# A change to a kernel

A Trainium2 kernel in Tile. Each change is traced through the code before it is run; then its result is given, and at the end why.

## The inputs

From the reference program:

~~~python
D_MODEL = 1024
BATCH = 1
SEQ = 1024
DEPTH = 1
N_META = 16
CHUNK = 64
PAD_FRONT = CHUNK - N_META
N_BRANCH = 3
BRANCH_WIDTH = D_MODEL
NORM_EPS = 1e-6
DT_MIN = 0.001
DT_MAX = 0.1
SSD_HEAD_DIM = 64
SSD_HEADS = BRANCH_WIDTH // SSD_HEAD_DIM
SSD_WIDTH = SSD_HEADS * SSD_HEAD_DIM
SSD_GROUPS = 2
SSD_STATE = 128
SSD_CONV = 4
SSD_XBC = SSD_WIDTH + 2 * SSD_GROUPS * SSD_STATE
SC_WIDTH = BRANCH_WIDTH
SC_CONV = 3
DN_HEAD_DIM = 128
DN_HEADS = BRANCH_WIDTH // DN_HEAD_DIM
DN_WIDTH = DN_HEADS * DN_HEAD_DIM
DN_CONV = 4
IN_SIZES = (
    SSD_WIDTH,
    SSD_XBC,
    SSD_HEADS,
    SC_WIDTH,
    SC_WIDTH,
    SC_WIDTH,
    SC_WIDTH,
    3 * DN_WIDTH,
    DN_WIDTH,
    DN_HEADS,
    DN_HEADS,
    N_BRANCH * D_MODEL,
)
IN_WIDTH = sum(IN_SIZES)
kernel_name = "hybrid_ssd_shortconv_gdn_block"
_first_inputs = setup_inputs
_narrow_inputs = setup_inputs
~~~

The reference program's inputs, by name, type and shape:

~~~text
x: float32 [1, 1024, 1024]
meta_tokens: float32 [16, 1024]
norm_pre: float32 [1, 1024]
norm_post: float32 [1, 1024]
w_in: float32 [1, 1024, 13856]
ssd_conv_w: float32 [1, 4, 1536]
ssd_conv_b: float32 [1, 1536]
ssd_dt_bias: float32 [1, 16]
ssd_a_log: float32 [1, 16]
ssd_d: float32 [1, 16]
ssd_norm: float32 [1, 1024]
sc_conv_w: float32 [1, 3, 1024]
dn_conv_w: float32 [1, 4, 3072]
dn_dt_bias: float32 [1, 8]
dn_a_log: float32 [1, 8]
dn_norm: float32 [1, 128]
w_branch: float32 [1, 3, 1024, 1024]
w_out: float32 [1, 1024, 1024]
~~~

## The kernel

This version passes the check below. Parts that the changes do not touch are left out, as marked.

~~~python
from contextlib import ExitStack
import concourse.bass as bass
import concourse.tile as tile
from concourse import mybir
from concourse.masks import make_identity
from concourse._compat import with_exitstack
F32 = mybir.dt.float32
F32R = mybir.dt.float32r
F16 = mybir.dt.float16
AF = mybir.ActivationFunctionType
ALU = mybir.AluOpType
PSUM = bass.MemoryType.PSUM
DRAM = bass.MemoryType.DRAM
P = 128
D = 1024
KT = D // P
SEQ = 1024
META = 16
TK = META + SEQ
HALO = 4
XO, XW = 48, 1088
HALF = 512
EPS = 1e-6
NCH = 1 + SEQ // P
C_SZ, C_SX, C_SB, C_SC, C_DT = 0, 1024, 2048, 2304, 2560
C_CB, C_CC, C_CH, C_CG = 2576, 3600, 4624, 5648
C_Q, C_K, C_V, C_DZ = 6672, 7696, 8720, 9744
C_DB, C_DA, C_G = 10768, 10776, 10784
SSD_H, DN_H = 16, 8
NDEC = SSD_H + DN_H
NSM = NDEC + DN_H
LEVELS = 7
PS_DENSE, PS_MIX = 3, 4
ORDER = (2, 1, 0)
HK = KT // 2
GAPS = {"sm": 1.0, 8: 2.3, 7: 2.0, 6: 1.75, 5: 1.45, "s0": 2.0, "sd": 2.4, "sx": 2.0, "sg": 2.0, "sl": 2.6}
class Block:
    def __init__(self, i, l, n, t0, c0):
        self.i, self.l, self.n, self.t0, self.c0 = i, l, n, t0, c0
        self.w = l * n
        self.toks = slice(t0, t0 + l * n)
        self.outs = slice(t0 - META, t0 - META + l * n)
        self.chunks = slice(c0, c0 + n)
        self.levels = l.bit_length() - 1
    def tok(self, j):
        return slice(self.t0 + j * self.l, self.t0 + (j + 1) * self.l)
    def out(self, j):
        return slice(self.t0 - META + j * self.l, self.t0 - META + (j + 1) * self.l)
    def col(self, j):
        return slice(j * self.l, (j + 1) * self.l)
    def split(self, ap):
        return ap.rearrange("p (c f) -> p c f", c=self.n)
# ... lines 53 to 55 left out
BLOCKS = (B0, B1, B2)
BIG = (B1, B2)
def three(t0):
    n = TK - t0
    b = n // 6 * 2
    return [(t0, n - 2 * b), (t0 + n - 2 * b, b), (t0 + n - b, b)]
TWO = [(META, HALF), (META + HALF, HALF)]
# ... lines 63 to 68 left out
):
    nc = tc.nc
    V, A, GP, PE, DMA = nc.vector, nc.scalar, nc.gpsimd, nc.tensor, nc.sync
    w_in, w_branch, w_out = w_in[0], w_branch[0], w_out[0]
    x, out = x[0], out[0]
    def hand_pool(name, bufs=1, **kw):
        st = ExitStack()
        return st.enter_context(tc.tile_pool(name=name, bufs=bufs, reuse_waits="tile", **kw)), st
    pers = ctx.enter_context(tc.tile_pool(name="pers", bufs=1))
# ... lines 78 to 81 left out
    dram = ctx.enter_context(tc.tile_pool(name="dram", bufs=1, space=DRAM))
    def mt(name):
        return psm.tile([P, 512], F32, tag="m", name=name)
    y_sd = [dram.tile([P, SEQ], F32, name=f"y_sd{i}") for i in range(KT)]
    cum_d = dram.tile([NDEC, TK], F32, name="cum_d")
    OPS = ("11", "n21", "t2", "t3", "t1", "t4", "22")
    opd = {s: {o: dram.tile([P, HK, HALF], F32, name=f"{s}_{o}") for o in OPS}
           for s in ("x", "dn", "sc", "sd", "wo")}
    conv = {(i, j): dram.tile([P, HK, HALF], F32, name=f"conv{i}{j}") for i in range(2) for j in range(2)}
    def quarters(s, i, j):
        return [opd[s][n] for n in {(0, 0): ("11",), (0, 1): ("t1", "t3"), (1, 0): ("n21",), (1, 1): ("22",)}[i, j]]
    def background(eng, *args, **kw):
        tc.keep_in_program_order(eng.dma_start(*args, **kw))
    def sums(s, straight=None):
        o = dict(opd[s], **(straight or {}))
        for dst, a, b in (("t1", None, "11"), ("t3", None, "22"), ("t2", "t1", "22"), ("t4", "t2", "n21")):
            if a:
                background(GP, o[dst], o[a])
                yield 0
            background(GP, o[dst], o[b], accum_op=ALU.add, max_dma_last_dim=2048)
            yield 0
    rin_d = [dram.tile([1, SEQ], F32, name=f"rin_d{g}") for g in range(2)]
    ident = pers.tile([P, P], F32, name="ident")
    make_identity(nc, ident)
    eps = pers.tile([P, 1], F32, name="eps")
    V.memset(eps, EPS)
    warm = pers.tile([P, 1], F32, name="warm")
    A.activation(warm, eps, AF.Sqrt)
    snw = pers.tile([P, KT], F32, name="snw")
    nsnw = pers.tile([P, KT], F32, name="nsnw")
    xh, xl = (xp.tile([P, KT, XW], F32R, name=n, align_bytes=256)[:, :, XO:XO + TK] for n in ("xh", "xl"))
    jobs, raws, splits = [], {}, {}
    def load_raw(i):
        if i < len(jobs) and i not in raws:
            raw = wp.tile([P, KT, P], F32, tag="wraw", name=f"raw{i}")
            DMA.dma_start(raw, jobs[i][0].rearrange("(k p) f -> p k f", p=P))
            raws[i] = raw
    def split(i):
        if i < len(jobs) and i not in splits:
            load_raw(i)
            w = wp.tile([P, 2, KT, P], F32R, tag="w", name=f"w{i}")
            wh, wl = w[:, 0], w[:, 1]
            A.copy(wh, raws[i])
            V.tensor_tensor(wl, raws[i], wh.bitcast(F32), ALU.subtract)
            splits[i] = (wh, wl)
    def run_jobs(i0, i1):
        for i in range(i0, i1):
            split(i)
            load_raw(i + 1)
            w = splits.pop(i)
            for n, cost in enumerate(jobs[i][1](w)):
                if n == 10:
                    split(i + 1)
                    load_raw(i + 2)
                yield cost
    def dense(w, rh, rl, groups, use, m=P, name="d"):
        wh, wl = w
        for gi, (c0, n) in enumerate(groups):
            ps = psd.tile([P, 512], F32, tag="d", name=f"{name}{gi}")
# ... lines 141 to 149 left out
            yield 3 * n
    def weave(mix, n_dense, gap):
        i0 = weave.done
        weave.done = i0 + n_dense
# ... lines 154 to 163 left out
        for _ in stream:
# ... lines 165 to 168 left out
    gain = pool.tile([P, D], F32, name="gain", tag="sca", bufs=1)
    ntile = (TK + P - 1) // P
    def norm_load(i):
        n = min(P, TK - i * P)
        xt = pool.tile([P, D], F32, name=f"xt{i}", tag="tm", bufs=3)
        if i == 0:
            DMA.dma_start(xt[META:], x[0:P - META, :])
            DMA.dma_start(xt[:META], meta)
            GP.dma_start(gain, norm_pre.broadcast_to([P, D]))
        else:
            DMA.dma_start(xt[:n], x[i * P - META:i * P - META + n, :])
        return xt, n
    def norm_tile(i, xt, n):
        sq = pool.tile([P, D], F32, name=f"sq{i}", tag="zT", bufs=2)
        rs = pool.tile([P, 1], F32, name=f"rs{i}", tag="rs", bufs=3)
# ... lines 184 to 199 left out
    identh = cst.tile([P, P], F16, name="identh")
    tri = cst.tile([P, P], F32, name="tri")
    masks = cst.tile([P, LEVELS, P], F16, name="masks")
    cols = cst.tile([P, 256], F32, name="cols")
    dcol = cst.tile([P, KT], F32, name="dcol")
    cmean = cst.tile([P, P], F32, name="cmean")
    cmeanr = cst.tile([P, P], F32R, name="cmeanr")
    eps2 = cst.tile([P, 1], F32, name="eps2")
    ndnw = cst.tile([P, 1], F32, name="ndnw")
    def constants():
# ... lines 210 to 213 left out
        GP.affine_select(out=tri, in_=tri, pattern=[[1, P]], compare_op=ALU.is_ge, fill=0.0, base=0,
                         channel_multiplier=-1)
        V.tensor_copy(identh, ident)
        for n in range(LEVELS):
            m = 1 << n
            nb = P // (2 * m)
            mk0 = pool.tile([P, P], F32, tag="R", name=f"mk{n}", bufs=2)
# ... lines 221 to 230 left out
        rows0 = pool.tile([P, P], F32, tag="vn", name="rows0", bufs=2)
        rows1 = pool.tile([P, P], F32, tag="vn", name="rows1", bufs=2)
# ... lines 233 to 250 left out
    def dn_cw(k, t):
        c = k * 24 + t
        return cols[:, c:c + 1]
    def sc_cw(k, t):
        c = 96 + k * 8 + t
        return cols[:, c:c + 1]
    def sd_cw(k, t):
        c = 128 + k * 12 + t
        return cols[:, c:c + 1]
    def sd_cb(t):
        return cols[:, 176 + t:177 + t]
    dnw = cols[:, 196:197]
    dt_tm = cst.tile([P, NCH, SSD_H], F32, name="dt_tm")
    beta = cst.tile([P, NCH, DN_H], F32, name="beta")
    nbeta = cst.tile([P, NCH, DN_H], F32, name="nbeta")
    ncum = cst.tile([P, NCH, NDEC], F32, name="ncum")
    necum = cst.tile([P, NCH, NDEC], F32, name="necum")
    edec = cst.tile([P, NCH, NDEC], F32, name="edec")
    etot = cst.tile([P, NCH, NDEC], F32, name="etot")
    sm_parts = {}
    def scalars_load():
        wraw = pool.tile([P, KT, NSM], F32, name="smw", tag="AH128", bufs=2)
        for c0, o0, n in ((C_DT, 0, SSD_H), (C_DA, SSD_H, DN_H), (C_DB, NDEC, DN_H)):
            DMA.dma_start(wraw[:, :, o0:o0 + n], w_in[:, c0:c0 + n].rearrange("(k p) f -> p k f", p=P))
        bias = pool.tile([P, NSM], F32, name="smbias", tag="S", bufs=2)
# ... lines 276 to 278 left out
        alog = pool.tile([P, NDEC], F32, name="alog", tag="S", bufs=2)
        DMA.dma_start(alog[:, 0:SSD_H], ssd_a_log.broadcast_to([P, SSD_H]))
        DMA.dma_start(alog[:, SSD_H:NDEC], dn_a_log.broadcast_to([P, DN_H]))
        swa = pool.tile([P, KT, 2, NSM], F32R, name="swa", tag="XU128", bufs=2)
        swb = pool.tile([P, KT, 2, NSM], F32R, name="swb", tag="XU128", bufs=2)
# ... lines 284 to 287 left out
        sp = pool.tile([2 * NSM, TK], F32, name="sproj", tag="vT", bufs=1)
        add2 = pool.tile([2 * NSM, NSM], F32, name="add2", tag="vn", bufs=2)
        V.tensor_tensor(add2, ident[:2 * NSM, 0:NSM], ident[:2 * NSM, NSM:2 * NSM], ALU.add)
        sm_parts.update(bias=bias, alog=alog, sp=sp, add2=add2)
        def products():
            for gi, (c0, n) in enumerate(three(0)):
                o = psd.tile([P, 512], F32, tag="d", name=f"sm{gi}")[:2 * NSM, :n]
                for k in range(KT):
                    PE.matmul(o, lhsT=swa[:, k].rearrange("p a f -> p (a f)"), rhs=xh[:, k, c0:c0 + n],
                              start=k == 0, stop=False)
                    PE.matmul(o, lhsT=swb[:, k].rearrange("p a f -> p (a f)"), rhs=xl[:, k, c0:c0 + n],
                              start=False, stop=k == KT - 1)
                    if k < KT - 1:
                        yield 2 * n
                A.copy(sp[:, c0:c0 + n], o)
                yield 2 * n
        return products()
    def scalars():
        bias, alog, sp, add2 = (sm_parts[n] for n in ("bias", "alog", "sp", "add2"))
        def t(name, tag, dt=F32):
            return pool.tile([P, NCH, NDEC], dt, name=name, tag=tag + "128", bufs=2)
        ps = mt("smt")
# ... lines 310 to 313 left out
        v = pool.tile([P, NCH, NSM], F32, name="smv", tag="F128", bufs=2)
# ... lines 315 to 322 left out
        ea = pool.tile([P, NDEC], F32, name="smea", tag="vn", bufs=2)
        A.activation(e, vd, AF.Abs)
        A.activation(e, e, AF.Exp, scale=-1.0)
# ... lines 326 to 365 left out
    def big(name, tag, bufs, n=TK):
        return pool.tile([P, n], F32, name=name, tag=tag, bufs=bufs)
    def tmp(name, n=TK + HALO):
        return pool.tile([P, n], F32, name=name, tag="t", bufs=5)
    def tmaj(name):
        return pool.tile([P, NCH, P], F32, name=name, tag="tm", bufs=3)
    def sq_mat(b, name, tag, bufs, dt=F32):
        return pool.tile([b.l, b.n, b.l], dt, name=f"{name}_{b.i}", tag=f"{tag}{b.l}", bufs=bufs)
    def conv_job(cw, dst, t0, name, bias=None):
        def go(w):
            raw = tmp(name + "raw")
# ... lines 377 to 391 left out
        return go
    def act_job(dst, name, fn=AF.Silu):
        def go(w):
            yield from dense(w, xh, xl, TWO,
                             lambda o, c0, n: A.activation(dst[:, c0 - META:c0 - META + n], o, fn), name=name)
        return go
    def lazy(col, fn):
        jobs.append((w_in[:, col:col + P], fn))
    def cum_row(hd, name):
        r = tmp(name)
        DMA.dma_start(r[:, :TK], cum_d[hd:hd + 1, :].broadcast_to([P, TK]))
        return r
    def decay(row, hd, b, name):
        f = sq_mat(b, name, "F", 2)
        V.tensor_tensor(f, b.split(row[:b.l, b.toks]), ncum[:b.l, b.chunks, hd:hd + 1].broadcast_to([b.l, b.n, b.l]),
                        ALU.add)
        GP.affine_select(out=f, in_=f, pattern=[[0, b.n], [1, b.l]], compare_op=ALU.is_ge, fill=-30000.0, base=0,
                         channel_multiplier=-1)
        A.activation(f, f, AF.Exp)
        return f
    def to_tm(src, b, name, t0=0):
        ps = mt(f"{name}{b.i}")
        for j in range(b.n):
            tk = b.tok(j)
            PE.transpose(ps[:b.l, j * P:(j + 1) * P], src[:, tk.start - t0:tk.stop - t0], ident)
        return ps[:b.l, :b.n * P].rearrange("p (c f) -> p c f", f=P)
    def dn_jobs(h, tiles):
        n = f"dn{h}"
        def k(w):
            kq = tiles["kq"] = pool.tile([P, 2, TK], F32, name=n + "kq", tag="kq", bufs=2)
            tiles["k"], tiles["q"] = kq[:, 0, :], kq[:, 1, META:]
            yield from conv_job(lambda i: dn_cw(i, 8 + h), tiles["k"], 0, n + "k")(w)
        def q(w):
            yield from conv_job(lambda i: dn_cw(i, h), tiles["q"], META, n + "q")(w)
        def z(w):
            tiles["z"] = big(n + "z", "zT", 2, SEQ)
            yield from act_job(tiles["z"], n + "z")(w)
        def v(w):
            tiles["v"] = big(n + "v", "vT", 1)
            yield from conv_job(lambda i: dn_cw(i, 16 + h), tiles["v"], 0, n + "v")(w)
        lazy(C_K + h * P, k)
        lazy(C_Q + h * P, q)
        lazy(C_DZ + h * P, z)
        lazy(C_V + h * P, v)
    def dn_mix(h, tiles):
        qT, kT, vT, zT = (tiles[c] for c in "qkvz")
# ... lines 438 to 443 left out
        rn = pool.tile([P, NCH], F32, name=n + "rn", tag="rn", bufs=2)
# ... lines 445 to 453 left out
        A.activation(rn, rn, AF.Sqrt, bias=eps)
# ... lines 455 to 471 left out
        PT, Y, AH, AL, XU = {}, {}, {}, {}, {}
        def idb(b):
            return identh[:b.l, None, :b.l].broadcast_to([b.l, b.n, b.l])
        for b in BLOCKS:
# ... lines 476 to 499 left out
            XU[b] = pool.tile([b.l, 2 * b.w + b.l], F16, name=f"{n}XU{b.i}", tag=f"XU{b.l}", bufs=2)
            yield 1500
        def U(b):
            return b.split(XU[b][:, 0:b.w])
        def X(b):
            return b.split(XU[b][:, b.w:2 * b.w])
        def parity(ap, m, odd):
            return ap.rearrange("p (q h i) -> p q h i", h=2, i=m)[:, :, odd, :]
        def both(b, m):
            pair = XU[b][:, 0:2 * (b.w + m)].rearrange("p (u r) -> p u r", u=2)[:, :, 0:b.w]
            return pair.rearrange("p u (q h i) -> p u q h i", h=2, i=m)[:, :, :, 0, :]
        def masked(b, lv):
            c = sq_mat(b, f"{n}C{lv}", "C", 4, F16)
            V.tensor_tensor(c, AH[b], masks[:b.l, lv:lv + 1, :b.l].broadcast_to([b.l, b.n, b.l]), ALU.mult)
            return c
        C = {b: masked(b, 0) for b in BLOCKS}
# ... lines 516 to 523 left out
        for lv in range(1, LEVELS):
            m = 1 << lv
            todo = [b for b in BLOCKS if lv < b.levels]
            Z = {}
# ... lines 528 to 554 left out
        E = {}
# ... lines 556 to 575 left out
        S = None
        tail = []
        for b in BLOCKS:
            po = None if b is B0 else psm.tile([P, 512], F32, tag="o", name=f"{n}o{b.i}", bufs=1)
            for j in range(b.n):
                c = b.c0 + j
                if S is None:
                    R = vtm[:b.l, c, :]
                else:
                    pks = mt(f"{n}ks{c}")
                    PE.matmul(pks[:b.l, :P], lhsT=kT[:, b.tok(j)], rhs=S, start=True, stop=True)
                    R = pool.tile([P, P], F32, name=f"{n}R{c}", tag="R", bufs=2)
                    V.scalar_tensor_tensor(R, pks[:, :P], necum[:, c, hd:hd + 1], vtm[:, c, :], ALU.mult, ALU.add)
                    yield 1000
                pvn = mt(f"{n}pn{c}")
                PE.matmul(pvn[:b.l, :P], lhsT=Y[b][:, j, :], rhs=R, start=True, stop=True)
                vn = pool.tile([P, P], F32, name=f"{n}vn{c}", tag="vn", bufs=2)
                A.mul(vn[:b.l], pvn[:b.l, :P], beta[:b.l, c, h:h + 1])
                yield 1000
                Sn = None
                if c < NCH - 1:
                    psu = mt(f"{n}su{c}")
                    PE.matmul(psu[:, :P], lhsT=kd[:b.l, c, :], rhs=vn[:b.l], start=True, stop=True)
                    Sn = pool.tile([P, P], F32, name=f"{n}S{c}", tag="S", bufs=2)
                    if S is None:
# ... lines 601 to 603 left out
                if b is not B0:
                    oo = po[:, j * P:(j + 1) * P]
                    PE.matmul(oo, lhsT=S, rhs=ec[:, b.out(j)], start=True, stop=False)
                    PE.matmul(oo, lhsT=vn, rhs=PT[b][:, j, :], start=False, stop=True)
                S = Sn
                yield 1000
            if b is B0:
                continue
            osq = pool.tile([P, HALF], F32, name=f"{n}osq{b.i}", tag="An128", bufs=2)
            A.activation(osq, po, AF.Square)
            GP.tensor_tensor(osq, osq, qT[:, b.outs], ALU.add)
            oh = pool.tile([P, HALF], F32R, name=f"{n}oh{b.i}", tag="PT128", bufs=2)
            A.copy(oh, osq)
            ol = pool.tile([P, HALF], F32R, name=f"{n}ol{b.i}", tag="ol", bufs=2)
            GP.tensor_tensor(ol, osq, oh.bitcast(F32), ALU.subtract)
            V.scalar_tensor_tensor(zT[:, b.outs], po, dnw if h // HK == b.i - 1 else ndnw, zT[:, b.outs],
                                   ALU.mult, ALU.mult)
            tail.append((b, osq, oh, ol))
        yield 4500
        for b, osq, oh, ol in tail:
            pm = mt(f"{n}ms{b.i}")
            PE.matmul(pm, lhsT=cmeanr, rhs=oh, start=True, stop=False)
            PE.matmul(pm, lhsT=cmeanr, rhs=ol, start=False, stop=True)
            A.activation(osq, pm, AF.Sqrt, bias=eps2)
            V.reciprocal(osq, osq)
            V.tensor_tensor(zT[:, b.outs], zT[:, b.outs], osq, ALU.mult)
            yield 1500
        for j in range(2):
            for dst in quarters("dn", h // HK, j):
                DMA.dma_start(dst[:, h % HK, :], zT[:, j * HALF:(j + 1) * HALF])
    def sc_jobs(t):
        n = f"sc{t}"
        tl = {}
        h0 = META - 2
        def c(w):
            tl["c"] = tmp(n + "c")
            yield from dense(w, xh, xl, three(h0), lambda o, c0, m: A.copy(tl["c"][:, c0:c0 + m], o), name=n + "c")
        def hh(w):
            ch = tl["c"]
            yield from dense(w, xh, xl, three(h0),
                             lambda o, c0, m: V.tensor_tensor(ch[:, c0:c0 + m], o, ch[:, c0:c0 + m], ALU.mult),
                             name=n + "h")
            acc = tl["a"] = big(n + "a", "sca", 1, SEQ)
            V.tensor_scalar(acc, ch[:, h0:h0 + SEQ], sc_cw(0, t), None, ALU.mult)
            for k in range(1, 3):
                V.scalar_tensor_tensor(acc, ch[:, h0 + k:h0 + k + SEQ], sc_cw(k, t), acc, ALU.mult, ALU.add)
            for j in range(2):
                (GP if t == KT - 1 else DMA).dma_start(conv[t // HK, j][:, t % HK, :], acc[:, j * HALF:(j + 1) * HALF])
        return (C_CC + t * P, c), (C_CH + t * P, hh)
    pairs = {}
    def pair(i):
        if i not in pairs:
            pairs[i] = pool.tile([P, 2, TK], F32, name=f"pair{i}", tag="kq", bufs=2)
        return pairs[i]
    def sdg_jobs(g, grp):
        n = f"sg{g}"
        def bj(w):
            grp["B"] = big(n + "B", "vT", 1)
            yield from conv_job(lambda i: sd_cw(i, 8 + g), grp["B"], 0, n + "B", sd_cb(8 + g))(w)
        def cj(w):
            grp["C"] = pair(g)[:, 0, :]
            yield from conv_job(lambda i: sd_cw(i, 10 + g), grp["C"], META, n + "C", sd_cb(10 + g))(w)
        lazy(C_SB + g * P, bj)
        lazy(C_SC + g * P, cj)
    def sd_jobs(t, tiles):
        n = f"sd{t}"
        def xj(w):
            tiles["x"] = pair(t % 2)[:, 1, :]
            yield from conv_job(lambda i: sd_cw(i, t), tiles["x"], 0, n + "x", sd_cb(t))(w)
        def zj(w):
            tiles["z"] = big(n + "z", "zT", 2, SEQ)
            tiles["r"] = [cum_row(2 * t + a, f"{n}r{a}") for a in range(2)]
            yield from act_job(tiles["z"], n + "z")(w)
        lazy(C_SX + t * P, xj)
        lazy(C_SZ + t * P, zj)
    def sdg_mix(g, grp):
        n = f"sg{g}"
        BT, CT = grp["B"], grp["C"]
        Btm = grp["Btm"] = tmaj(n + "Btm")
        cb = grp["cb"] = {}
        for b in BLOCKS:
            pb = to_tm(BT, b, n + "pb")
            A.copy(Btm[:b.l, b.chunks, :], pb)
            yield 1000
            if b is B0:
                continue
            pc = mt(f"{n}cb{b.i}")
            for j in range(b.n):
                PE.matmul(pc[:, b.col(j)], lhsT=BT[:, b.tok(j)], rhs=CT[:, b.out(j)], start=True, stop=True)
            cb[b] = sq_mat(b, n + "cb", "An", 2)
            A.copy(cb[b], b.split(pc))
            yield 750
    def sd_mix(t, grp, tiles):
        CT, Btm, cb = grp["C"], grp["Btm"], grp["cb"]
        xT, zT = tiles["x"], tiles["z"]
        n = f"sm{t}"
        h0 = 2 * t
        if t % 4 == 0:
            grp["sqa"] = {b: pool.tile([P, b.w], F32, name=f"sqa{t}_{b.i}", tag="Y128", bufs=2) for b in BIG}
        sqa = grp["sqa"]
        rows = tiles["r"]
        ec = rows[0][:, META:TK]
        xd, xw = tmaj(n + "xd"), tmaj(n + "xw")
        def per_head(src, b):
            return src[:b.l, b.chunks, h0:h0 + 2].unsqueeze(3).broadcast_to([b.l, b.n, 2, 64])
        def heads(ap):
            return ap.rearrange("p c (a b) -> p c a b", a=2)
        H = {b: pool.tile([P, b.n, P], F32, name=f"{n}H{b.i}", tag="XU128", bufs=2) for b in BIG}
        for b in BLOCKS:
# ... lines 713 to 716 left out
            yield 800 if b is B0 else 1600
            psu = mt(f"{n}su{b.i}")
            for j in range(b.n):
                c = b.c0 + j
                if c == NCH - 1:
                    continue
                PE.matmul(psu[:, j * P:(j + 1) * P], lhsT=Btm[:b.l, c, :], rhs=xw[:b.l, c, :], start=True, stop=True)
            for j in range(b.n):
                c = b.c0 + j
                if c == NCH - 1:
                    continue
# ... lines 728 to 730 left out
                else:
                    for a in range(2):
                        sl = slice(a * 64, (a + 1) * 64)
                        V.scalar_tensor_tensor(Hn[:, sl], H[b][:, j, sl], etot[:, c, h0 + a:h0 + a + 1],
                                               psu[:, j * P + a * 64:j * P + (a + 1) * 64], ALU.mult, ALU.add)
            if b is not B0:
                G = []
                for a in range(2):
                    f = decay(rows[a], h0 + a, b, f"{n}F{a}")
                    A.activation(ec[a * 64:(a + 1) * 64, b.outs], rows[a][a * 64:(a + 1) * 64, b.toks], AF.Exp)
                    V.tensor_tensor(f, f, cb[b], ALU.mult)
                    G.append(f)
                    yield 2600
                po = psm.tile([P, 512], F32, tag="o", name=f"{n}o{b.i}", bufs=1)
                for j in range(b.n):
                    PE.matmul(po[:, b.col(j)], lhsT=H[b][:, j, :], rhs=CT[:, b.out(j)], start=True, stop=True)
            if b is B0:
                continue
            pdg = mt(f"{n}dg{b.i}")
            for j in range(b.n):
                for a in range(2):
                    sl = slice(a * 64, (a + 1) * 64)
                    PE.matmul(pdg[sl, b.col(j)], lhsT=xd[:, b.c0 + j, sl], rhs=G[a][:, j, :], start=True, stop=True)
            V.tensor_tensor(ec[:, b.outs], po, ec[:, b.outs], ALU.mult)
            V.scalar_tensor_tensor(xT[:, b.toks], xT[:, b.toks], dcol[:, t:t + 1], pdg, ALU.mult, ALU.add)
            V.tensor_tensor(xT[:, b.toks], xT[:, b.toks], ec[:, b.outs], ALU.add)
            V.tensor_tensor(zT[:, b.outs], xT[:, b.toks], zT[:, b.outs], ALU.mult)
            yield 600
        A.dma_start(y_sd[t], zT)
        for b in BIG:
            if t % 4 == 0:
                A.activation(sqa[b], zT[:, b.outs], AF.Square)
            else:
                sq = pool.tile([P, b.w], F32, name=f"{n}sq{b.i}", tag="PT128", bufs=2)
                A.activation(sq, zT[:, b.outs], AF.Square)
                V.tensor_tensor(sqa[b], sqa[b], sq, ALU.add)
        if t % 4 == 3:
            yield 3000
            for b in BIG:
                ps = mt(f"{n}ms{b.i}")
                sh = pool.tile([P, b.w], F32R, name=f"{n}sh{b.i}", tag="PT128", bufs=2)
                A.copy(sh, sqa[b])
                sl = pool.tile([P, b.w], F32R, name=f"{n}sl{b.i}", tag="ol", bufs=2)
                V.tensor_tensor(sl, sqa[b], sh.bitcast(F32), ALU.subtract)
                PE.matmul(ps, lhsT=cmeanr, rhs=sh, start=True, stop=False)
                PE.matmul(ps, lhsT=cmeanr, rhs=sl, start=False, stop=True)
                A.activation(sqa[b], ps, AF.Sqrt, bias=eps, scale=P / 512)
                V.reciprocal(sqa[b][0:1, :], sqa[b][0:1, :])
                A.dma_start(rin_d[t // 4][:, b.outs], sqa[b][0:1, :])
    def right_x():
        for i in range(2):
            for j in range(2):
                ts = slice(META + j * HALF, META + (j + 1) * HALF)
                for u in range(2):
                    ks = slice(i * HK + 2 * u, i * HK + 2 * u + 2)
                    t = tmp(f"xr{i}{j}{u}")[:, :SEQ].rearrange("p (k t) -> p k t", k=2)
                    h, l = xh[:, ks, ts].bitcast(F32), xl[:, ks, ts].bitcast(F32)
                    if i == j:
                        V.tensor_tensor(t, h, l, ALU.add)
                    else:
                        V.scalar_tensor_tensor(t, h, -1.0, l, ALU.mult, ALU.subtract)
                    for dst in quarters("x", i, j):
                        background(A, dst[:, 2 * u:2 * u + 2, :], t)
                    yield 0
    def turns(*gens):
        gens = list(gens)
        while gens:
            for g in list(gens):
                if next(g, None) is None:
                    gens.remove(g)
                else:
                    yield 0
    wo_straight = {n: w_out[i * HALF:(i + 1) * HALF, i * HALF:(i + 1) * HALF].rearrange("(k p) f -> p k f", p=P)
                   for i, n in enumerate(("11", "22"))}
    def right_wo():
        for i in range(2):
            for u in range(2):
                rows = w_out[(i * HK + 2 * u) * P:(i * HK + 2 * u + 2) * P, (1 - i) * HALF:(2 - i) * HALF]
                t = tmp(f"won{i}{u}")[:, :SEQ].rearrange("p (k t) -> p k t", k=2)
                background(DMA, t, rows.rearrange("(k p) f -> p k f", p=P))
                yield 0
                A.mul(t, t, -1.0)
                for dst in quarters("wo", i, 1 - i):
                    background(A, dst[:, 2 * u:2 * u + 2, :], t)
                yield 0
    dnt = [{} for _ in range(DN_H)]
    sdt = [{} for _ in range(KT)]
    grps = [{}, {}]
    plan = []
    def slot(kind, mix, *fns):
        n0 = len(jobs)
        for f in fns:
            f()
        plan.append((kind, mix, len(jobs) - n0))
    def chain(*gens):
        for g in gens:
            yield from g()
    sc = iter([f for t in range(KT) for f in sc_jobs(t)])
    def sc_next(n):
        for _ in range(n):
            lazy(*next(sc))
    def beside(main, side, every):
        for n, want in enumerate(main()):
            yield want
            if n % every == every - 1:
                next(side, None)
    pause = lambda n: (0 for _ in range(n))
    early = (lambda: (yield from chain(right_x, lambda: turns(sums("x"), right_wo()),
                                       lambda: turns(sums("wo", wo_straight), pause(6)))))()
    late = sums("dn")
    slot("dn", None, lambda: dn_jobs(0, dnt[0]))
    for h, n in enumerate((2, 2, 2, 2, 2, 2, 1, 1)):
        fs = [lambda h=h: dn_jobs(h + 1, dnt[h + 1])] if h < DN_H - 1 else [
            lambda: sdg_jobs(0, grps[0]), lambda: sd_jobs(0, sdt[0])]
        slot(4 + n, lambda h=h: beside(lambda: dn_mix(h, dnt[h]), early, 9), *fs, lambda n=n: sc_next(n))
    for t in range(KT):
        g = t // 4
        gens = ([lambda g=g: sdg_mix(g, grps[g])] if t % 4 == 0 else []) + [
            lambda t=t, g=g: sd_mix(t, grps[g], sdt[t])]
        mix = lambda gens=gens: beside(lambda: chain(*gens), late, 9)
        fs = []
        if t == 3:
            fs.append(lambda: sdg_jobs(1, grps[1]))
        fs.append((lambda t=t: sd_jobs(t + 1, sdt[t + 1])) if t < KT - 1 else lambda: sc_next(2))
        kind = {0: "s0", 3: "sx", 4: "sg", KT - 1: "sl"}.get(t, "sd")
        slot(kind, mix, *fs)
    tiles0 = [norm_load(i) for i in range(3)]
    smd = scalars_load()
    load_raw(0)
    first = run_jobs(0, 1)
    def take(gen, n):
        for _ in range(n):
            next(gen, None)
    for i in range(ntile):
        norm_tile(i, *tiles0[i])
        if i + 3 < ntile:
            tiles0.append(norm_load(i + 3))
        if i in (2, 5, 8):
            take(smd, KT)
            take(first, KT)
        if i == 7:
            constants()
    for _ in first:
        pass
    weave.done = 1
    plan[0] = ("sm", scalars(), plan[0][2] - 1)
    for kind, mix, n in plan:
        weave(mix() if callable(mix) else mix, n, GAPS[kind])
    wk_st.close()
    cst_st.close()
# ... lines 881 to 883 left out
    c1 = ctx.enter_context(tc.tile_pool(name="c1", bufs=1, reuse_waits="tile"))
    psc = ctx.enter_context(tc.tile_pool(name="psc", bufs=2, space=PSUM, reuse_waits="tile"))
    c2 = []
    PAIRS = 4
    SUB, ADD = ALU.subtract, ALU.add
    def block(tag):
        return c1.tile([P, HK, HALF], F32, name=tag + "_", tag=tag)
    spare = {}
    def ring(tag, shape, dt, bufs=4):
        spare[tag] = [c1.tile(list(shape), dt, name=f"{tag}_{n}", tag=tag, bufs=bufs) for n in range(bufs)]
    def take_tile(tag, shape, dt, name, bufs=4):
        return spare[tag].pop(0) if spare.get(tag) else c1.tile(list(shape), dt, name=name, tag=tag, bufs=bufs)
    def bank(tag):
        return psc.tile([P, 2, HALF], F32, tag=tag, name="p" + tag)
    def cols_of(src, c0=0):
        def load(t, i, j):
            DMA.dma_start(t, src[i * HALF:(i + 1) * HALF, c0 + j * HALF:c0 + (j + 1) * HALF].rearrange(
                "(k p) f -> p k f", p=P))
        return load
    groups = []
    merged, gate = {}, {}
    class Group:
        def __init__(self, kind, b):
            self.n, self.kind, self.b = len(groups), kind, b
            self.blk, self.raw, self.t, self.w, self.ps, self.st = {}, {}, {}, {}, {}, {}
            self.wsrc = {"g": cols_of(w_in, C_G + b * D), "b": cols_of(w_branch[b]), "cg": cols_of(w_in, C_CG),
                         "cb": cols_of(w_in, C_CB)}.get(kind)
            self.ops = opd[("sd", "sc", "dn")[b] if kind == "b" else "x"]
            if kind == "o":
                self.ops = dict(opd["wo"], **wo_straight)
        def load(self, *tags):
            for tag in tags:
                i, j = int(tag[1]) - 1, int(tag[2]) - 1
                if self.kind == "o":
                    self.blk[tag] = merged[j, i]
                else:
                    if self.n or tag not in self.blk:
                        self.blk[tag] = block(tag)
                    self.wsrc(self.blk[tag], j, i)
    POST = ("cg", "cb")
    for b in ORDER:
        for kind in "gb":
            groups.append(Group(kind, b))
        if b == ORDER[0]:
            for kind in POST:
                groups.append(Group(kind, 0))
    groups.append(Group("o", 0))
    last = len(groups) - 1
    def wk(t, u):
        return t[:, :, u * 256:(u + 1) * 256]
    NEG = (1, 4, 5)
    BANK = "yzyyzyz"
    LEFT = ("a11", "a12", "s2", "a21", "a11", "a22", "a12")
    def from_stream(g, ph):
        return g.n == 0 and ph < 2
    def t_load(g, ph):
        if from_stream(g, ph):
            return
        for u in range(2):
            t = g.raw[ph, u] = take_tile("tr", (P, 2, HALF), F32, f"tr{g.n}_{ph}{u}")
            DMA.dma_start(t, g.ops[OPS[ph]][:, 2 * u:2 * u + 2, :])
    def t_prep(g, ph, u):
        if from_stream(g, ph):
            ks, ts = slice(ph * HK + 2 * u, ph * HK + 2 * u + 2), slice(META, META + HALF)
            g.t[ph, u] = xh[:, ks, ts], xl[:, ks, ts]
            return
        h = take_tile("th", (P, 2, HALF), F32R, f"th{g.n}_{ph}{u}")
        l = c1.tile([P, 2, HALF], F32R, name=f"tl{g.n}_{ph}{u}", tag="tl", bufs=4)
        src = g.raw.pop((ph, u))
        A.copy(h, src)
        V.tensor_tensor(l, src, h.bitcast(F32), SUB)
        g.t[ph, u] = h, l
    def w_prep(g, ph, u):
        k = g.blk
        if ph == 2:
            if u == 0 and g.n:
                k["s2"] = block("s2")
            V.tensor_tensor(wk(k["s2"], u), wk(k["a22"], u), wk(k["a21"], u), SUB)
        src = wk(k[LEFT[ph]], u)
        w = c1.tile([P, 2, HK, 256], F32R, name=f"w{g.n}_{ph}{u}", tag="w", bufs=3)
        if ph in NEG and not from_stream(g, ph):
            A.mul(w[:, 0], src, -1.0)
            V.scalar_tensor_tensor(w[:, 1], src, -1.0, w[:, 0].bitcast(F32), ALU.mult, SUB)
        else:
            A.copy(w[:, 0], src)
            V.tensor_tensor(w[:, 1], src, w[:, 0].bitcast(F32), SUB)
        g.w[ph, u] = w
    def left_sum(g, dst, x, y, op):
        k = g.blk
        for u in range(2):
            V.tensor_tensor(wk(k[dst], u), wk(k[x], u), wk(k[y], u), op)
    def product(g, ph, q):
        u = q // 2
        fresh = ph in (0, 4) or (g.n, ph) == (0, 1)
        if fresh and q % 2 == 0:
            g.ps[BANK[ph], u] = bank(BANK[ph])
        o = g.ps[BANK[ph], u][:, q % 2, :]
        w = g.w[ph, u]
        cs = slice((q % 2) * P, (q % 2 + 1) * P)
        for k in range(HK):
            th, tl = g.t[ph, k // 2]
            r1, r2 = th[:, k % 2, :], tl[:, k % 2, :]
            PE.matmul(o, lhsT=w[:, 0, k, cs], rhs=r1, start=fresh and k == 0, stop=False, skip_group_check=not fresh)
            PE.matmul(o, lhsT=w[:, 0, k, cs], rhs=r2, start=False, stop=False, skip_group_check=not fresh)
            PE.matmul(o, lhsT=w[:, 1, k, cs], rhs=r1, start=False, stop=k == HK - 1, skip_group_check=not fresh)
    def passing(g, ph, u):
        if ph == 0 and g.n:
            g.ps["z", u] = bank("z")
            A.copy(g.ps["z", u], g.ps["y", u])
        elif ph in (0, 2, 3):
            t = g.st[ph, u] = c1.tile([P, 2, HALF], F32, tag=f"u{ph or 3}", name=f"u{ph}_{g.n}{u}", bufs=2)
            A.copy(t, g.ps["y", u])
    def quarter_tile(store, name, i, j):
        if (i, j) not in store:
            store[i, j] = c2[0].tile([P, HK, HALF], F32, name=f"{name}{i}{j}", tag=f"{name}{i}{j}")
        return store[i, j]
    def finish(g, i, j, u):
        t = g.ps["y" if (i, j) == (1, 0) else "z", u]
        part = {(0, 0): None if g.n else 0, (1, 1): 3, (0, 1): 2}.get((i, j))
        if part is not None:
            k = g.st.pop((part, u))
            V.tensor_tensor(k, t, k, ADD)
            t = k
        qs = slice(2 * u, 2 * u + 2)
        if g.kind == "g":
            if u == 0:
                gate.pop((i, j), None)
            A.activation(quarter_tile(gate, "gt", i, j)[:, qs, :], t, AF.Sigmoid)
        elif g.kind == "cg":
            A.activation(t, t, AF.Silu)
            cv = gate[i, j][:, qs, :]
            V.tensor_tensor(cv, t, cv, ALU.mult)
        elif g.kind == "cb":
            cv = gate[i, j][:, qs, :]
            V.scalar_tensor_tensor(cv, t, 1.0 if i == j else -1.0, cv, ALU.mult, ALU.mult)
            for dst in quarters("sc", i, j):
                GP.dma_start(dst[:, qs, :], cv)
        elif g.kind == "b":
            gt, m = gate[i, j][:, qs, :], quarter_tile(merged, "mg", i, j)[:, qs, :]
# ... lines 1023 to 1034 left out
    def out_setup():
        fin["gpost"] = c1.tile([P, D], F32, name="gpost", tag="gpost", bufs=2)
        DMA.dma_start(fin["gpost"], norm_post.broadcast_to([P, D]))
        fin["ss"] = c1.tile([P, SEQ // P, 4], F32, name="oss", tag="oss")
        fin["junk"] = c1.tile([P, HALF], F32, name="ojunk", tag="rin")
    def residual(tag, t0):
        xr = block(tag).rearrange("p k f -> p (k f)")
        for v in range(2):
            t = t0 + v
            fin["x", t] = xr[:, v * D:(v + 1) * D]
            DMA.dma_start(fin["x", t], x[t * P:(t + 1) * P, :])
    def out_piece(i, j, q, src, dst):
        t = i * PAIRS + q
        ss = fin["ss"][:, t, :]
        A.activation(fin["junk"], src, AF.Square, accum_out=ss[:, j:j + 1])
        V.tensor_tensor(dst, src, fin["gpost"][:, j * HALF:(j + 1) * HALF], ALU.mult)
        fin["o", t, j] = dst
        if ("o", t, 1 - j) not in fin:
            return
        tot = ss[:, 2:3]
        V.tensor_tensor(tot, ss[:, 0:1], ss[:, 1:2], ADD)
        A.activation(tot, tot, AF.Sqrt, bias=eps, scale=1.0 / D)
        V.reciprocal(tot, tot)
        for jj in (1 - j, j):
            es = slice(jj * HALF, (jj + 1) * HALF)
            o = fin["o", t, jj]
            V.scalar_tensor_tensor(o, o, tot, fin["x", t][:, es], ALU.mult, ADD)
            (DMA if jj else A).dma_start(out[t * P:(t + 1) * P, es], o)
    def scale_tasks():
        todo = []
        def close():
            i, j, u, t, r = todo.pop(0)
            n = i * HK + 2 * u
            for k in range(2):
                w = (snw if i == j else nsnw)[:, n + k:n + k + 1]
                V.scalar_tensor_tensor(t[:, k, :], t[:, k, :], w, r, ALU.mult, ALU.mult)
            for dst in quarters("sd", i, j):
                background(GP, dst[:, 2 * u:2 * u + 2, :], t)
        for i in range(2):
            for j in range(2):
                js = slice(j * HALF, (j + 1) * HALF)
                for u in range(2):
                    if todo:
                        close()
                    if u == 0:
                        r = take_tile("rin", (P, HALF), F32, f"rin{i}{j}", 1)
                        DMA.dma_start(r, rin_d[i][:, js].broadcast_to([P, HALF]))
                    t = c1.tile([P, 2, HALF], F32, name=f"ys{i}{j}{u}", tag="gpost", bufs=2)
                    for k in range(2):
                        background(GP, t[:, k, :], y_sd[i * HK + 2 * u + k][:, js])
                    todo.append((i, j, u, t, r))
                    yield 0
                    yield 0
        close()
    scale, sd_sums, sc_sums = scale_tasks(), sums("sd"), sums("sc")
    tick = c1.tile([P, 1], F32, name="tick", tag="tick")
    sc0 = 7 * (2 + len(POST))
    def extra(n, q):
        if q == 2 and 8 <= n < 25:
            next(scale, None)
        side = sc_sums if n in range(sc0 + 1, sc0 + 7) else sd_sums if n in range(sc0 + 8, sc0 + 20, 2) else None
        if q == 3 and side is not None:
            h = groups[n // 7].t[n % 7, 0][0]
            tc.keep_in_program_order(GP.tensor_copy(tick, h[:, 0, 0:1].bitcast(F32)))
            next(side, None)
    PARKED = {0: (0, 0), 3: (1, 1), 4: (1, 0), 5: (0, 1)}
    g0 = groups[0]
    with tc.high_priority(offset=400):
        g0.load("a11")
    for tag in ("a22", "a12", "a21"):
        g0.blk[tag] = block(tag)
    ring("tr", (P, 2, HALF), F32)
    ring("rin", (P, HALF), F32, 1)
    g0.blk["s2"] = block("s2")
    ring("th", (P, 2, HALF), F32R)
    with tc.high_priority(offset=400):
        for u in range(2):
            t_prep(g0, 0, u)
            w_prep(g0, 0, u)
    g0.load("a12", "a22", "a21")
    steps = [(g, ph) for g in groups for ph in range(7)]
    for n, (g, ph) in enumerate(steps):
        nxt = groups[g.n + 1] if g.n < last else None
        prev = groups[g.n - 1] if g.n else None
# ... lines 1119 to 1122 left out
        if (g.n, ph) == (0, 2):
            xp_st.close()
            c2.append(ctx.enter_context(tc.tile_pool(name="c2", bufs=1, side="right", reuse_waits="tile")))
        if g.kind == POST[0] and ph in PARKED:
            ij = PARKED[ph]
            gate.pop(ij, None)
            DMA.dma_start(quarter_tile(gate, "gt", *ij), conv[ij])
        if g.kind == "o":
            if ph == 0:
# ... lines 1132 to 1137 left out
        for q in range(PAIRS):
# ... lines 1139 to 1144 left out
            if q == 1:
                if ph == 3:
                    left_sum(g, "a11", "a11", "s2", ADD)
                elif ph == 4:
                    left_sum(g, "a12", "a12", "s2", SUB)
                elif ph == 6 and nxt is not None and nxt.kind != "o":
                    left_sum(nxt, "a21", "a11", "a21", SUB)
            if q % 2:
                if ph == 0 and prev is not None:
                    finish(prev, 0, 1, u)
                elif ph == 2:
# ... lines 1156 to 1166 left out
_INS = ["x", "meta_tokens", "norm_pre", "norm_post", "w_in", "ssd_conv_w", "ssd_conv_b", "ssd_dt_bias", "ssd_a_log",
        "ssd_d", "ssd_norm", "sc_conv_w", "dn_conv_w", "dn_dt_bias", "dn_a_log", "dn_norm", "w_branch", "w_out"]
_OUTS = [((1, 1024, 1024), "float32")]
def kernel(**inputs):
# ... lines 1171 to 1177 left out
    for name in _INS:
        a = _np.ascontiguousarray(inputs[name])
        arrays[f"in_{name}_dram"] = a
        args.append(nc.dram_tensor(f"in_{name}_dram", a.shape, _mybir.dt.from_np(a.dtype), kind="ExternalInput").ap())
    for i, (shape, dtype) in enumerate(_OUTS):
        dt = _mybir.dt.from_np(_np.dtype(dtype))
        args.append(nc.dram_tensor(f"out_{i}_dram", shape, dt, kind="ExternalOutput").ap())
# ... lines 1185 to 1190 left out
~~~

## The check

Each version is built for the chip and then run in the instruction-level simulator with its race detector on. The run must end, and the outputs must be finite and agree with the reference within bounds. A version can fail by a data race, a semaphore race, a deadlock, NaN or inf, wrong values, a read of memory that it has not written, or a refusal by the build. The simulator fills memory that was never written with NaN and refuses most reads of bytes that still belong to an earlier tile. Tile gives a tile its slot at its first write; tiles of one tag take their slots in the order in which the code first writes them, while other ready work may be reordered; a deadlock over slots is found when the kernel is built.

## Change 1, to the kernel above

~~~diff
--- before.py
+++ after.py
@@ -766,17 +766,16 @@
                 V.tensor_tensor(sqa[b], sqa[b], sq, ALU.add)
         if t % 4 == 3:
             yield 3000
+            ps = mt(f"{n}ms")
             for b in BIG:
-                ps = mt(f"{n}ms{b.i}")
-                sh = pool.tile([P, b.w], F32R, name=f"{n}sh{b.i}", tag="PT128", bufs=2)
-                A.copy(sh, sqa[b])
-                sl = pool.tile([P, b.w], F32R, name=f"{n}sl{b.i}", tag="ol", bufs=2)
-                V.tensor_tensor(sl, sqa[b], sh.bitcast(F32), ALU.subtract)
-                PE.matmul(ps, lhsT=cmeanr, rhs=sh, start=True, stop=False)
-                PE.matmul(ps, lhsT=cmeanr, rhs=sl, start=False, stop=True)
-                A.activation(sqa[b], ps, AF.Sqrt, bias=eps, scale=P / 512)
-                V.reciprocal(sqa[b][0:1, :], sqa[b][0:1, :])
-                A.dma_start(rin_d[t // 4][:, b.outs], sqa[b][0:1, :])
+                for j in range(b.n):
+                    c = b.c0 - 1 + j
+                    PE.matmul(ps[:, 2 * c:2 * c + 2], lhsT=sqa[b][:, b.col(j)], rhs=cmean[:, 0:2], start=True, stop=True)
+            r = pool.tile([P, SEQ // P], F32, name=f"{n}r", tag="rn", bufs=2)
+            A.activation(r, ps[:, :2 * SEQ // P].rearrange("p (c a) -> p c a", a=2)[:, :, 0], AF.Sqrt, bias=eps, scale=P / 512)
+            V.reciprocal(r, r)
+            with nc.allow_non_contiguous_dma(reason="a factor a token"):
+                A.dma_start(rin_d[t // 4].rearrange("o (c p) -> p (o c)", p=P), r)
     def right_x():
         for i in range(2):
             for j in range(2):
@@ -813,6 +812,23 @@
                 for dst in quarters("wo", i, 1 - i):
                     background(A, dst[:, 2 * u:2 * u + 2, :], t)
                 yield 0
+    def scale_first():
+        for j in range(2):
+            js = slice(j * HALF, (j + 1) * HALF)
+            r = pool.tile([P, HALF], F32, name=f"rin0{j}", tag="vT", bufs=1)
+            background(GP, r, rin_d[0][:, js].broadcast_to([P, HALF]))
+            for u in range(2):
+                t = tmp(f"ys0{j}{u}")[:, :SEQ].rearrange("p (k t) -> p k t", k=2)
+                for k in range(2):
+                    background(GP, t[:, k, :], y_sd[2 * u + k][:, js])
+                yield 0
+                yield 0
+                for k in range(2):
+                    w = (snw if j == 0 else nsnw)[:, 2 * u + k:2 * u + k + 1]
+                    V.scalar_tensor_tensor(t[:, k, :], t[:, k, :], w, r, ALU.mult, ALU.mult)
+                for dst in quarters("sd", 0, j):
+                    background(GP, dst[:, 2 * u:2 * u + 2, :], t)
+                yield 0
     dnt = [{} for _ in range(DN_H)]
     sdt = [{} for _ in range(KT)]
     grps = [{}, {}]
@@ -837,7 +853,7 @@
     pause = lambda n: (0 for _ in range(n))
     early = (lambda: (yield from chain(right_x, lambda: turns(sums("x"), right_wo()),
                                        lambda: turns(sums("wo", wo_straight), pause(6)))))()
-    late = sums("dn")
+    late, later = sums("dn"), scale_first()
     slot("dn", None, lambda: dn_jobs(0, dnt[0]))
     for h, n in enumerate((2, 2, 2, 2, 2, 2, 1, 1)):
         fs = [lambda h=h: dn_jobs(h + 1, dnt[h + 1])] if h < DN_H - 1 else [
@@ -847,7 +863,7 @@
         g = t // 4
         gens = ([lambda g=g: sdg_mix(g, grps[g])] if t % 4 == 0 else []) + [
             lambda t=t, g=g: sd_mix(t, grps[g], sdt[t])]
-        mix = lambda gens=gens: beside(lambda: chain(*gens), late, 9)
+        mix = lambda gens=gens, t=t: beside(lambda: chain(*gens), late if t < 5 else later, 6 if t < 5 else 3)
         fs = []
         if t == 3:
             fs.append(lambda: sdg_jobs(1, grps[1]))
@@ -947,7 +963,7 @@
             ks, ts = slice(ph * HK + 2 * u, ph * HK + 2 * u + 2), slice(META, META + HALF)
             g.t[ph, u] = xh[:, ks, ts], xl[:, ks, ts]
             return
-        h = take_tile("th", (P, 2, HALF), F32R, f"th{g.n}_{ph}{u}")
+        h = c1.tile([P, 2, HALF], F32R, name=f"th{g.n}_{ph}{u}", tag="th", bufs=4)
         l = c1.tile([P, 2, HALF], F32R, name=f"tl{g.n}_{ph}{u}", tag="tl", bufs=4)
         src = g.raw.pop((ph, u))
         A.copy(h, src)
@@ -960,7 +976,7 @@
                 k["s2"] = block("s2")
             V.tensor_tensor(wk(k["s2"], u), wk(k["a22"], u), wk(k["a21"], u), SUB)
         src = wk(k[LEFT[ph]], u)
-        w = c1.tile([P, 2, HK, 256], F32R, name=f"w{g.n}_{ph}{u}", tag="w", bufs=3)
+        w = take_tile("w", (P, 2, HK, 256), F32R, f"w{g.n}_{ph}{u}", 3)
         if ph in NEG and not from_stream(g, ph):
             A.mul(w[:, 0], src, -1.0)
             V.scalar_tensor_tensor(w[:, 1], src, -1.0, w[:, 0].bitcast(F32), ALU.mult, SUB)
@@ -1070,7 +1086,7 @@
                 V.scalar_tensor_tensor(t[:, k, :], t[:, k, :], w, r, ALU.mult, ALU.mult)
             for dst in quarters("sd", i, j):
                 background(GP, dst[:, 2 * u:2 * u + 2, :], t)
-        for i in range(2):
+        for i in (1,):
             for j in range(2):
                 js = slice(j * HALF, (j + 1) * HALF)
                 for u in range(2):
@@ -1090,7 +1106,7 @@
     tick = c1.tile([P, 1], F32, name="tick", tag="tick")
     sc0 = 7 * (2 + len(POST))
     def extra(n, q):
-        if q == 2 and 8 <= n < 25:
+        if q == 2 and 9 <= n < 18:
             next(scale, None)
         side = sc_sums if n in range(sc0 + 1, sc0 + 7) else sd_sums if n in range(sc0 + 8, sc0 + 20, 2) else None
         if q == 3 and side is not None:
@@ -1105,8 +1121,8 @@
         g0.blk[tag] = block(tag)
     ring("tr", (P, 2, HALF), F32)
     ring("rin", (P, HALF), F32, 1)
+    ring("w", (P, 2, HK, 256), F32R, 3)
     g0.blk["s2"] = block("s2")
-    ring("th", (P, 2, HALF), F32R)
     with tc.high_priority(offset=400):
         for u in range(2):
             t_prep(g0, 0, u)
~~~

### Trace

1. The diff, in order.
 - `sd_mix`, tail at `t % 4 == 3`: the F32R split in tags PT128 and ol goes. One `mt` bank, fp32 matmuls against `cmean`, a `[P, 8]` tile in tag rn and a transposing store to `rin_d` come in.
 - `scale_first`: tags vT and t, DRAM reads of `rin_d[0]` and `y_sd[0..3]`, DRAM writes to the `sd` quarters with i = 0.
 - `late, later` and the `mix` lambda: the side generator and its rate change (6 for t < 5, then 3 on `later`).
 - `t_prep`/`w_prep`: th leaves the ring scheme, w joins it with 3 slots.
 - `scale_tasks`: i = 1 only. `extra`: window 9 to 17.
 - Set-up: `ring("w", ...)` in, `ring("th", ...)` out.

2. Are the new matmuls legal, and do they compute the same mean? `c = b.c0 - 1 + j`: B1 has c0 = 1, giving c = 0..3; B2 has c0 = 5, giving 4..7. Output columns are 0:2, 8:10 in the middle, and 14:16 last. `lhsT` is `[128,128]` fp32 in SBUF, `rhs` is `[128,2]` fp32, output is `[128,2]` fp32 in PSUM. The result is token by column, sum over partitions of sqa times cmean, with the same `scale=P / 512`. `cmean` lives in `cst`; its fill is in the omitted lines of `constants`.

3. Do eight `start=True` groups in one bank destroy each other? The Trainium skill (PSUM page) says that `first_mm` clears bits over the bank and quadrants, not data. Each group is a single matmul with `stop=True` on its own columns, so nothing accumulates after a later clear. The data survives.

4. Activation reads `ps[:, :16]` as `[P, 8, 2]`, element 0: columns 0, 2, .., 14, all written. The output r is `[P, 8]`. Tag rn otherwise holds `[P, 9]`, bufs=2, so it fits. `V.reciprocal(r, r)` is SBUF only.

5. The store: `rin_d` is `[1,1024]`, viewed as `p (o c)`. Partition p, column c lands at token c·128 + p, which is exactly the token of matmul c's output row p. There are 1024 four-byte runs, 64 per engine over 16, far below the 65,535 limit. Correct and bounded.

6. `scale_first` values: i = 0, so n = 2u, and `snw if j == 0` matches `snw if i == j`. Store target `quarters("sd", 0, j)[.., 2u:2u+2, :]` matches the old one. `rin_d[0]` is written in `sd_mix(3)`, and `y_sd[0..3]` in t = 0..3, all traced before t = 5. The fill of `snw` and `nsnw` is in lines not printed.

7. Can tag vT deadlock? The last earlier user is `grp["B"]` of g = 1, read in `sdg_mix(1)` at t = 4. `rin00` comes at t = 5 and `rin01` only after the two scalings with `rin00` have been traced. It closes there.

8. Can tag t (5 slots) deadlock? At slot t = 5: two rows of t = 5, a conv raw, then two rows of t = 6, plus one ys. In program order the raw is dead before `zj` calls `cum_row`, so at most 2 + 2 + 1 = 5 are live, if the omitted lines of `conv_job` take no second tmp. At t = 7 there are two rows, the `sc` tile c and one ys. No cycle appears in the printed lines.

9. Does every generator run to its end? `sums` yields 1 + 1 + 2 + 2 = 6. Printed yields of `sdg_mix`: B0 one, B1 two, B2 two, making 5. Printed yields of `sd_mix`: B0 one; B1 and B2 each 1600, two of 2600, and 600, so four each: 9 in all, and 10 at t % 4 == 3.
 With every = 6: t = 0 has 14 (n = 5, 11) giving 2; t = 1, 2, 3 give 1 each; t = 4 gives 2. The total is 7, at least 6. `late` finishes.

10. And `later`? Per (j, u) it has three yields: after the loads, an idle one, and after the store. Four pairs need 12 advances. With every = 3: t = 5 has 9 yields (n = 2, 5, 8) giving 3, t = 6 gives 3, t = 7 has 10 (n = 2, 5, 8) giving 3. The total is 9.
 Advances 1-3 do (0,0), 4-6 do (0,1), 7-9 do (1,0). The pair j = 1, u = 1 is never traced.

11. Does anything else advance `later`? `beside` calls only `next(side, None)`, and after the main generator ends it stops. No hunk adds a drain, and the unchanged lines cannot name the new variable. The one doubt: four lines at the head of the block loop of `sd_mix` are left out. A yield there on each of three blocks would make 12, 12 and 13, which is 4 + 4 + 4 = 12 advances. The printed lines do not show one.

12. Consequence on the printed count: `quarters("sd", 0, 1)` is t1 and t3. Their `[:, 2:4, :]` halves are not written by anyone, because `scale_tasks` now runs `for i in (1,)`. `sums("sd")` then does `background(GP, o["t1"], o["11"] accumulate)`, which reads the unwritten half of t1. The simulator's fill there is NaN.

13. `scale_tasks` with i = 1: four pairs at two yields is 8, plus one advance for the final `close()`, 9 in all. Window 9..17 gives exactly 9. `sd_sums` starts at n = 36. Closed.

14. The rings: `ring("w")` makes three tiles, and `take_tile` pops them for the first three `w_prep` calls in order, with shape and dtype equal and bufs=3. th is now made where it is written, with the same tag, shape and bufs=4; phases 0 and 1 of group 0 come from the stream and need none. Tag rin: (1,0) takes the ring tile, (1,1) a new one after it. Sizes are unchanged.

15. Weighing: the matmul mean, the store, tags and rings hold. The one fault is the short count for `later`, 9 advances against 12, certain on every schedule unless an unprinted yield exists in `sd_mix`. It would first show as NaN out of the `sd` quarters t1 and t3. The forecast is NaN, with that doubt priced in.

Verdict before the run: it produces NaN or inf (chance of passing: 42 in 100).

### Result

The version produced NaN or inf.

~~~text
NonfiniteError: sd_t1_106 has 131072 nan elements, 50%
~~~

## Trying a fix

Step 10 of the trace found this: `later` gets 9 advances of the 12 it needs. Pair j = 1, u = 1 leaves `[:, 2:4, :]` of `sd_t1` unwritten, 128·2·512 = 131072 of 262144 elements, the message's 50%. Dropping the idle yield lowers the need to 8.

~~~diff
--- before.py
+++ after.py
@@ -823,5 +823,4 @@
                     background(GP, t[:, k, :], y_sd[2 * u + k][:, js])
                 yield 0
-                yield 0
                 for k in range(2):
                     w = (snw if j == 0 else nsnw)[:, 2 * u + k:2 * u + k + 1]
~~~

Four pairs at two yields make 8 advances, within the 9 printed, so the last store is traced before `wk_st.close()`. Each ys tile is held for fewer advances, and tag t still has at most five live tiles by the printed lines. `scale_tasks` keeps its exact 9 and `sd_sums` its 6. The remaining risk is a second fault in the values that the NaN hid, which seems small. Chance of passing: 88 in 100.

The patched version passed the check.

The pass confirms that eight advances reach every store within the printed 9, and that the changed values stay within bounds; the patched version was not run on a chip. The patch cures the fault. It gives up the idle advance between loading a pair and scaling it, and keeps the rest of the change. `beside` with a smaller interval would be another place to mend. The forecast's "at most five live tiles" rests partly on left-out lines of `conv_job`.

## Why change 1 failed

The deciding rule comes from the code: a generator that nobody drains emits only what its advances reach. Before the change, `scale_tasks` covered i = 0 as well. Its eight pairs at two yields and the final `close()` need 17 advances, and the old window `8 <= n < 25` gave exactly 17. A chip would be harmed too (not run): no instruction writes those DRAM bytes, so sums and products take whatever lies there.

The trace in hindsight. The forecast was right. Step 10 decided it, and step 12 placed the hole. Step 11 is false in "The one doubt: four lines at the head of the block loop": three more lines of `sd_mix` are left out further down, before the `else:` of the state update, and could also have held a yield. The failing run settles both places: extra yields enough to finish `later` would have filled t1. Steps 2 and 6 rested on left-out fills of `cmean`, `snw` and `nsnw`, and step 8 on `conv_job`. The NaN count does not settle the values of steps 2 and 6, but the pass of the patched version bears them out; that the failing version was built and reached the simulator already shows no deadlock over slots there.

To carry over. When work moves into a generator advanced at intervals by another and never drained, count the advances over every slot that drives it against the number needed to reach its last store.
